# A change to a kernel

A Trainium2 kernel in raw Bass. Each change is traced through the code before it is run; then its result is given, and at the end why.

## The inputs

From the reference program:

~~~python
D_MODEL = 1024
BATCH = 1
SEQ = 256
DEPTH = 2
CHUNK = 64
EPS = 1e-6
F32 = jnp.float32
SC_WIDTH = 512
SC_KERNEL = 3
SSM_D_INNER = 1024
SSM_HEAD_DIM = 64
SSM_HEADS = SSM_D_INNER // SSM_HEAD_DIM
SSM_GROUPS = 4
SSM_STATE = 128
SSM_CONV = 4
SSM_CONV_DIM = SSM_D_INNER + 2 * SSM_GROUPS * SSM_STATE
GM_WIDTH = 512
GM_GROUPS = 4
GM_BLOCK = 128
GM_GROUP_DIM = GM_WIDTH // GM_GROUPS
POOL_WIDTH = 512
POOL_WINDOWS = (2, 4, 8, 16)
POOL_GROUP = POOL_WIDTH // len(POOL_WINDOWS)
N_BRANCH = 4
IN_A = 3 * SC_WIDTH
IN_B = SSM_D_INNER + SSM_CONV_DIM + SSM_HEADS
IN_C = 2 * GM_WIDTH
IN_D = POOL_WIDTH
IN_TOTAL = IN_A + IN_B + IN_C + IN_D
D_FF = 2816
N_EXPERTS = 8
TOP_K = 2
D_FF_EXPERT = 3584
N_DENSE = (DEPTH + 1) // 2
N_MOE = DEPTH // 2
kernel_name = "hybrid_parallel_gated_mixers_moe"
~~~

The reference program's inputs, by name, type and shape:

~~~text
x: float32 [1, 256, 1024]
norm1_g: float32 [2, 1024]
w_in: float32 [2, 1024, 6160]
w_gate: float32 [2, 1024, 4096]
sc_conv_w: float32 [2, 3, 512]
ssm_conv_w: float32 [2, 4, 2048]
ssm_conv_b: float32 [2, 2048]
ssm_dt_bias: float32 [2, 16]
ssm_a_log: float32 [2, 16]
ssm_d: float32 [2, 16]
ssm_norm_g: float32 [2, 1024]
gm_ln_g: float32 [2, 512]
gm_ln_b: float32 [2, 512]
gm_ws: float32 [2, 4, 128, 128]
gm_bias: float32 [2, 4, 128]
pool_map: float32 [2, 4, 128, 128]
pool_scale: float32 [2, 512]
w_br_a: float32 [2, 512, 1024]
w_br_b: float32 [2, 1024, 1024]
w_br_c: float32 [2, 512, 1024]
w_br_d: float32 [2, 512, 1024]
w_out: float32 [2, 1024, 1024]
norm2_g: float32 [2, 1024]
ffn_wg: float32 [1, 1024, 2816]
ffn_wu: float32 [1, 1024, 2816]
ffn_wd: float32 [1, 2816, 1024]
router_w: float32 [1, 1024, 8]
moe_wg: float32 [1, 8, 1024, 3584]
moe_wu: float32 [1, 8, 1024, 3584]
moe_wd: float32 [1, 8, 3584, 1024]
final_g: float32 [1024]
~~~

## The kernel

This version passes the check below. Parts that the changes do not touch are left out, as marked.

~~~python
from contextlib import ExitStack
import numpy as np
import concourse.bass as bass
from concourse import mybir
D = 1024
SEQ = 256
DEPTH = 2
P = 128
KT = D // P
TT = SEQ // P
UNIT = 2048
BLOCKS = UNIT // P
EPS = 1e-6
HEADS, HEAD_DIM, GROUPS = 16, 64, 4
SC_BLOCKS, XBC_BLOCKS, Z_BLOCKS = 4, 16, 8
D_FF, D_FFE, EXPERTS = 2816, 3584, 8
SC_K, SSM_K = 3, 4
FF_STEPS = D_FF // (2 * P)
CHUNK_F = 512
CHUNKS = D_FFE // CHUNK_F
ITEM_UNITS = 6 * CHUNKS
MAX_ITEMS = EXPERTS + (2 * SEQ) // (P + 1)
MIN_ITEMS = 2 * SEQ // P
RING = 3
AHEAD = 2
XBC, GU, GV, PD, A_H, A_B, A_C, ZB = 0, 16, 20, 24, 28, 32, 36, 40
N_PROJ = 48
IN_UNITS = N_PROJ // 2
EARLY = ("a", "c", "d")
EARLY_BLOCKS = len(EARLY) * (KT + 4)
EARLY_UNITS = KT * EARLY_BLOCKS // BLOCKS
B_UNITS = KT * KT // BLOCKS
OUT_UNITS = KT * KT // BLOCKS
U_EARLY = IN_UNITS
U_GB = U_EARLY + EARLY_UNITS
U_PB = U_GB + B_UNITS
U_OUT = U_PB + B_UNITS
MIX_UNITS = U_OUT + OUT_UNITS
FF_UNITS = 3 * FF_STEPS
RAW_E = 6
PLAN = (
# ... lines 42 to 47 left out
def early_event(layer, e):
    ends = [EARLY_BLOCKS * (n // 2) + (len(EARLY) * KT if n % 2 == 0 else EARLY_BLOCKS) for n in range(2 * KT)]
    own = [n for n in ends if n % BLOCKS]
    return ends[e], (own.index(ends[e]) + 1 + len(own) * layer if ends[e] % BLOCKS else None)
def columns(*parts):
    at, out = 0, {}
    for name, n in parts:
        out[name] = (at, at + n)
        at += n
    return out, at
PAR, N_PAR = columns(
    ("norm1", KT), ("norm2", KT), ("sc_w", SC_K * SC_BLOCKS), ("ssm_w", SSM_K * XBC_BLOCKS),
    ("ssm_b", XBC_BLOCKS), ("dt_bias", HEADS), ("a_log", HEADS), ("d_skip", 8), ("norm_g", 8),
    ("ln_g", 4), ("ln_b", 4), ("pool_scale", 4), ("w_dt", KT * HEADS), ("ws", 4 * P),
    ("gm_bias", 4 * P), ("pool_map", 4 * P))
PAR_FIRST = PAR["ws"][0]
CON, N_CON = columns(
    ("ident", P), ("upto", P), ("ones", P), ("after", P), ("iota", P), ("inv_count", 64),
    ("experts", EXPERTS), ("items", MAX_ITEMS * EXPERTS), ("eps", 1), ("moe_gain", KT), ("router", KT * EXPERTS))
def trunk(nc, x_in, par_in, con_in, fin_in, mix_w, ff_w, moe_w, out):
    f32, f32r, i32, u32 = mybir.dt.float32, mybir.dt.float32r, mybir.dt.int32, mybir.dt.uint32
    ACT, ALU, AX = mybir.ActivationFunctionType, mybir.AluOpType, mybir.AxisListType
    ds = bass.ds
    ctx = ExitStack()
    with ctx:
        def sb(name, shape, dt=f32):
            return ctx.enter_context(nc.sbuf_tensor(name, shape, dt))
        def sem(name):
            return ctx.enter_context(nc.semaphore(name))
# ... lines 77 to 80 left out
        with nc.sbuf_tensor("first_raw", [P, 2, UNIT], f32) as first_raw:
# ... lines 82 to 84 left out
        with nc.sbuf_tensor("proj_r", [P, N_PROJ, SEQ], f32r) as proj_r:
            pass
        proj = sb("proj", [P, N_PROJ, SEQ])
        with nc.sbuf_tensor("pool_tmp", [P, 24, SEQ], f32) as pool_tmp:
# ... lines 89 to 91 left out
        with nc.sbuf_tensor("tmp", [P, 16, SEQ], f32) as tmp:
# ... lines 93 to 103 left out
        ints = sb("ints", [P, 32], i32)
        PS = ctx.enter_context(nc.psum_tensor("psum", [P, 8, 512], f32))
        def bank(b, n=1):
            return PS[:, b:b + n, :].rearrange("p b n -> p (b n)")
        def tiles(ap, n=SEQ):
            return ap.rearrange("p (t n) -> p t n", n=n)
        def flat(ap):
            return ap.rearrange("p t n -> p (t n)")
        def P_(name, i=0, n=None):
            a, b = PAR[name]
            return par[:, a + i:(b if n is None else a + i + n)]
        def C_(name, i=0, n=None):
            a, b = CON[name]
            return con[:, a + i:(b if n is None else a + i + n)]
# ... lines 118 to 129 left out
        v_diag, v_mean = tmp[:, 8, :], tmp[:, 9, :]
        diag = scr[:, 0:SEQ]
        def gate_of(tile):
            at = 8 + 3 * (tile % 2)
            return tmp[:, at:at + 3, :]
        ff_g, ff_h = flat(proj[:, 40:42, :]), flat(proj[:, 42:44, :])
        pick_g = tiles(flat(proj[:, 44:45, :]), P)
        x_tok, x_gain = (flat(t).rearrange("p (t c) -> p t c", t=TT) for t in (sq, h))
        gain_row = scr[:, 0:D]
        ys_hi, ys_lo = flat(y_hi[:, 7:11, :]), flat(y_lo[:, 7:11, :])
        pickT = y_hi[:, 11, :]
        ssq, pre = small[:, 7, :, 0:2], small[:, 8, :, 0:1]
        std, rstd = small[:, 9, :, 0:1], small[:, 10, :, 0:1]
        gate_col = small[:, 11, 0, 0:1]
        spill = tiles(flat(proj[:, 40:48, :]), 512)
        hid_hi, hid_lo = y_hi[:, 0:2, :], y_lo[:, 0:2, :]
        tok_hi, tok_lo = (flat(t[:]).rearrange("p (t c) -> p t c", t=TT) for t in (yb_hi, yb_lo))
        xg_hi, xg_lo = (tiles(flat(t[:, 0:4, :]), P) for t in (y_hi, y_lo))
        hT_hi, hT_lo = (tiles(flat(t[:, 4:6, :]), P) for t in (y_hi, y_lo))
        pick = tiles(flat(y_hi[:, 6:7, :]), P)
        route = par[:, 0:1536]
        NT = EXPERTS
        at = [0]
        def table(*shape):
            n = int(np.prod(shape))
            ap = route[:, at[0]:at[0] + n]
            at[0] += n
            return ap.rearrange("p (a b) -> p a b", a=shape[0]) if len(shape) == 2 else ap
# ... lines 158 to 166 left out
        def home(v):
            return v + RING if v < RING else v % RAW_E
        def turn(v):
            n = home(v)
            return 1 if v < RING else (v - n) // RAW_E + (n >= RING)
        def raw_e(v):
            if v in outside:
                return outside[v]
            n = home(v)
            return raw[:, n, :] if n < RING else flat(proj[:, 8 * (n - RING):8 * (n - RING) + 8, :])
        raw_landed = [sem(f"raw_landed{i}") for i in range(RING)]
        raw_e_landed = [sem(f"raw_e_landed{i}") for i in range(RAW_E)]
        hi_done, lo_done, unit_used = sem("hi_done"), sem("lo_done"), sem("unit_used")
        x_loaded = [sem(f"x_loaded{i}") for i in range(2)]
        con_loaded, par_loaded, par_rest_loaded, row_loaded, stored = (
            sem(n) for n in ("con_loaded", "par_loaded", "par_rest_loaded", "row_loaded", "stored"))
        outside_landed = {v: sem(f"outside_landed{v}") for v in outside}
        dve_order, gp_order = sem("dve_order"), sem("gp_order")
        S = {n: sem(n) for n in (
            "sq_done", "sq_added", "norm_sum", "std_done", "diag_done", "rstd_ps", "h_done", "h_hi_done", "h_lo_done", "dt_sum", "dt_row", "dt_raw",
            "win_done", "gelu_done", "mean_sum", "dev_sq", "var_sum", "v_std", "v_diag", "v_rstd", "v_norm", "v_T", "v_T_sb",
            "ws_masked", "s_done", "pooled", "pool_out", "a_sc", "a_exp", "da_done", "masks_done", "dt_w", "dt_ln", "conv_acc", "conv_done",
            "z_done", "xs_T", "xdt_done", "cb_ps", "cb_done", "seg_in", "seg_done", "dec_exp", "score_done", "y_ps",
            "y_done", "yb_sq", "yb_sq_added", "yb_sum", "yb_std", "yb_diag", "yb_rstd", "ya_f", "ya_hi", "ya_lo", "yc_f",
            "yc_hi", "yc_lo", "yd_f", "yd_hi", "yd_lo", "yb_f", "yb_hi", "yb_lo", "early_ps", "gate_done", "early_added", "gate_b_done", "merge_done",
            "m_hi", "m_lo", "silu_done", "mult_done", "hid_done",
            "acc_zero", "ff_bank", "y_bank", "x_added", "xg_done", "xT_ps", "x_tok_done", "ssq_done", "pre_done",
            "tok_std", "rstd_done", "router_ps", "gap_exp", "gap_in", "sel_done",
            "pos_ps", "items_done", "tables_done", "zeros_done",
            "tok_hi_done", "tok_lo_done", "pick_done", "pick_g_done", "gather_ps", "pickT_ps", "pickT_done", "gate_col",
            "xg_hi_done", "xg_lo_done", "hT_ps", "hT_hi_done", "hT_lo_done", "esilu_done", "eh_done",
            "ys_hi_done", "ys_lo_done", "scatter_ps", "item_added", "end_ps", "end_added", "end_sq", "end_gain", "out_act", "out_dve")}
        PAIRS = KT // 2
        MOE_U = MIX_UNITS + FF_UNITS + MIX_UNITS
        def base_of(layer):
            return layer * (MIX_UNITS + FF_UNITS)
        def last_split(layer, u):
            return layer == DEPTH - 1 and u + AHEAD >= MIX_UNITS
        block = ctx.enter_context(nc.Block())
        @block.sync
        def _(sp):
            def load(src, first, j, i=0):
                u = first + j + RING * i
                sp.wait_ge(lo_done, u + 1)
                sp.dma_start(raw[:, (first + j) % RING, :], src).then_inc(raw_landed[(first + j) % RING], 16)
            for half in range(2):
                sp.dma_start(x[:, 4 * half:4 * half + 4, :], x_in[:, 4 * half:4 * half + 4, :]).then_inc(x_loaded[half], 16)
            sp.dma_start(con[:], con_in).then_inc(con_loaded, 16)
            for layer in range(DEPTH):
                if layer:
                    sp.wait_ge(S["yb_lo"], 2 * layer)
                    sp.wait_ge(S["h_done"], 2 * PAIRS * layer)
                sp.dma_start(par[:, :PAR_FIRST], par_in[layer, :, :PAR_FIRST]).then_inc(par_loaded, 16)
                for j in range(RING):
                    load(mix_w[layer, j, :, :], base_of(layer), j)
                sp.dma_start(par[:, PAR_FIRST:], par_in[layer, :, PAR_FIRST:]).then_inc(par_rest_loaded, 16)
                with sp.Fori(1, MIX_UNITS // RING) as i:
                    for j in range(RING):
# ... lines 225 to 229 left out
            def load_first(v):
                landed = outside_landed[v] if v in outside else raw_e_landed[home(v)]
                sp.dma_start(raw_e(v), moe_w[v, :, :]).then_inc(landed, 16)
            sp.wait_ge(S["yb_sum"], DEPTH)
            load_first(0)
            load_first(1)
            sp.wait_ge(S["yb_rstd"], DEPTH)
            sp.dma_start(gain_row, fin_in).then_inc(row_loaded, 16)
            sp.wait_ge(S["m_lo"], PAIRS * DEPTH)
            load_first(2)
            assert MOE_U % RING == 0
# ... lines 241 to 253 left out
            def load_e(unit, v, after):
                sp.wait_ge(lo_done, RING + MOE_U + after + 1)
                sp.dma_start(raw_e(v), moe_w[ds(unit, 1), :, :].rearrange("a p n -> (a p) n")).then_inc(raw_e_landed[v % RAW_E], 16)
# ... lines 257 to 280 left out
        def _(act):
            A = nc.scalar.activation
            def split(first, j, i=0):
                slot = (first + j) % RING
                u = first + j + RING * i
                act.wait_ge(raw_landed[slot], 16 * ((first + j) // RING + i + 1))
                act.wait_ge(unit_used, u + 1)
                A(hi[:, slot, :], raw[:, slot, :], ACT.Copy).then_inc(hi_done, 1)
            def used(u):
                act.wait_ge(unit_used, RING + u + 1)
            def norm(n):
                act.wait_ge(S["norm_sum"], n + 1)
                A(tiles(stat[:, 0:TT], 1), PS[:, 4:4 + TT, 0:1], ACT.Sqrt, bias=C_("eps"), scale=1.0 / D).then_inc(S["std_done"], 1)
                for q in range(PAIRS):
                    act.wait_ge(S["h_done"], PAIRS * n + q + 1)
                    A(flat(h_hi[:, 2 * q:2 * q + 2, :]), flat(h[:, 2 * q:2 * q + 2, :]), ACT.Copy).then_inc(S["h_hi_done"], 1)
            def split_e(v, item=0):
                if v in outside:
                    act.wait_ge(outside_landed[v], 16)
                else:
                    act.wait_ge(raw_e_landed[home(v)], 16 * (turn(v) + item * (ITEM_UNITS // RAW_E)))
                act.wait_ge(unit_used, MOE_U + v + item * ITEM_UNITS + 1)
                A(hi[:, v % RING, :], raw_e(v), ACT.Copy).then_inc(hi_done, 1)
# ... lines 304 to 419 left out
            def gathered(first):
                for half in range(2):
                    act.wait_ge(S["gather_ps"], first + half + 1)
                    for k in range(4 * half, 4 * half + 4):
                        last = A(xg_hi[:, k, :], bank(2 + half)[:, (k % 4) * P:(k % 4 + 1) * P], ACT.Copy, scale=C_("moe_gain", k, 1))
                    last.then_inc(S["xg_hi_done"], 1)
# ... lines 426 to 466 left out
            def tokens_in(half):
                for t in range(TT):
                    act.wait_ge(S["xT_ps"], TT * half + t + 1)
                    A(spill[:, 2 * half + t, :], bank(4 + 2 * t + half), ACT.Square, accum_out=ssq[:, t, half:half + 1]).then_inc(S["ssq_done"], 1)
            def tokens_kept(half):
                for t in range(TT):
                    A(x_tok[:, t, 512 * half:512 * half + 512], bank(4 + 2 * t + half), ACT.Copy).then_inc(S["x_tok_done"], 1)
# ... lines 474 to 517 left out
        def _(dve):
            V = nc.vector
            dve_n = [0]
            def link(ins):
                dve_n[0] += 1
                ins.then_inc(dve_order, 1)
                dve.wait_ge(dve_order, dve_n[0])
            def split(first, j, i=0):
                slot = (first + j) % RING
                dve.wait_ge(hi_done, first + j + RING * i + 1)
                V.tensor_tensor(lo[:, slot, :], raw[:, slot, :], hi[:, slot, :].bitcast(f32), ALU.subtract).then_inc(lo_done, 1)
            def rest(out_, whole, hi_part, signal):
                V.tensor_tensor(out_, whole, hi_part.bitcast(f32), ALU.subtract).then_inc(signal, 1)
            def squares(q):
                V.tensor_tensor(flat(sq[:, 2 * q:2 * q + 2, :]), flat(x[:, 2 * q:2 * q + 2, :]), flat(x[:, 2 * q:2 * q + 2, :]), ALU.mult)\
                    .then_inc(S["sq_done"], 1)
# ... lines 534 to 537 left out
                    last = V.tensor_scalar(diag[:, t * P:(t + 1) * P], C_("ident"), stat[:, t:t + 1], None, ALU.mult)
                last.then_inc(S["diag_done"], 1)
                dve.wait_ge(S["rstd_ps"], n + 1)
                def lows(q):
                    dve.wait_ge(S["h_hi_done"], PAIRS * n + q + 1)
                    rest(flat(h_lo[:, 2 * q:2 * q + 2, :]), flat(h[:, 2 * q:2 * q + 2, :]), flat(h_hi[:, 2 * q:2 * q + 2, :]), S["h_lo_done"])
# ... lines 544 to 550 left out
            def split_e(v, item=0):
                dve.wait_ge(hi_done, MOE_U + v + item * ITEM_UNITS + 1)
                V.tensor_tensor(lo[:, v % RING, :], raw_e(v), hi[:, v % RING, :].bitcast(f32), ALU.subtract).then_inc(lo_done, 1)
            def merged_low(layer, q):
                dve.wait_ge(S["m_hi"], PAIRS * layer + q + 1)
                rest(flat(h_lo[:, 2 * q:2 * q + 2, :]), flat(merged[:, 2 * q:2 * q + 2, :]), flat(h_hi[:, 2 * q:2 * q + 2, :]), S["m_lo"])
# ... lines 557 to 598 left out
            def into_experts(q):
                two = slice(2 * q, 2 * q + 2)
                V.tensor_tensor(flat(x[:, two, :]), flat(x[:, two, :]), bank(q), ALU.add).then_inc(S["x_added"], 1)
                dve.wait_ge(S["x_added"], q + 1)
                for k in (2 * q, 2 * q + 1):
                    last = V.tensor_scalar(h[:, k, :], x[:, k, :], C_("moe_gain", k, 1), None, ALU.mult)
                last.then_inc(S["xg_done"], 1)
            def added(q):
                link(V.tensor_tensor(flat(x[:, 2 * q:2 * q + 2, :]), flat(x[:, 2 * q:2 * q + 2, :]), bank(q), ALU.add))
                squares(q)
# ... lines 609 to 669 left out
                        last = V.tensor_scalar(v_diag[:, t * P:(t + 1) * P], C_("ident"), stat[:, t:t + 1], None, ALU.mult)
# ... lines 671 to 731 left out
                    V.tensor_tensor(tiles(scr[:], P), C_("ident").rearrange("p (a n) -> p a n", a=1).broadcast_to([P, n, P]),
                                    tiles(stat[:], 1).broadcast_to([P, n, P]), ALU.mult).then_inc(S["yb_diag"], 1)
# ... lines 734 to 769 left out
                    def hidden(i):
                        V.tensor_tensor(ff_h, ff_g, bank(5), ALU.mult).then_inc(S["mult_done"], 1)
                        dve.wait_ge(S["mult_done"], i + 1)
                        V.tensor_copy(flat(hid_hi), ff_h).then_inc(S["hid_done"], 1)
                        dve.wait_ge(S["hid_done"], 2 * i + 1)
                        rest(flat(hid_lo), ff_h, flat(hid_hi), S["hid_done"])
# ... lines 776 to 804 left out
                last = V.tensor_tensor(dst, C_("experts").rearrange("p (a b) -> p a b", a=1).broadcast_to([P, TT, NT]),
                                       place_f[:, :, n:n + 1].broadcast_to([P, TT, NT]), ALU.is_equal)
            link(last)
            V.tensor_tensor(chosen, first_e, other_e, ALU.add).then_inc(S["sel_done"], 1)
            dve.wait_ge(S["tok_std"], TT)
            V.reciprocal(rstd, std).then_inc(S["rstd_done"], 1)
            dve.wait_ge(S["sel_done"], 1)
            dve.wait_ge(S["pos_ps"], 1)
# ... lines 813 to 817 left out
            for t in range(TT):
                last = V.tensor_scalar(pick[:, t, :], C_("iota"), slot[:, t, 0:1], None, ALU.is_equal)
            last.then_inc(S["pick_done"], 1)
            dve.wait_ge(S["rstd_done"], 1)
            for half in range(2):
                for t in range(TT):
                    dve.wait_ge(S["tok_hi_done"], TT * half + t + 1)
                    some = slice(512 * half, 512 * half + 512)
                    V.scalar_tensor_tensor(tok_lo[:, t, some], bank(4 + 2 * t + half), rstd[:, t, :], tok_hi[:, t, some].bitcast(f32),
                                           ALU.mult, ALU.subtract).then_inc(S["tok_lo_done"], 1)
            def picks(item):
                for t in range(TT):
                    last = V.tensor_scalar(pick[:, t, :], C_("iota"), item_slot[:, t, ds(item, 1)], None, ALU.is_equal)
                last.then_inc(S["pick_done"], 1)
            def gathered(first):
                for half in range(2):
                    dve.wait_ge(S["xg_hi_done"], first + half + 1)
                    for k in range(4 * half, 4 * half + 4):
                        last = V.scalar_tensor_tensor(xg_lo[:, k, :], bank(2 + half)[:, (k % 4) * P:(k % 4 + 1) * P], C_("moe_gain", k, 1),
                                                      xg_hi[:, k, :].bitcast(f32), ALU.mult, ALU.subtract)
                    last.then_inc(S["xg_lo_done"], 1)
            def add_tokens(item, t):
                dve.wait_ge(S["scatter_ps"], TT * item + t + 1)
                V.tensor_tensor(x_tok[:, t, :], x_tok[:, t, :], bank(2, 2), ALU.add).then_inc(S["item_added"], 1)
            def gated(item, c):
                dve.wait_ge(S["esilu_done"], item * CHUNKS + c + 1)
                V.tensor_tensor(ff_h, ff_g, bank(5), ALU.mult).then_inc(S["eh_done"], 1)
            def body(item, final):
                v = 4
                for c in range(CHUNKS):
# ... lines 848 to 857 left out
                    if ahead:
                        for _ in range(3):
                            split_e(v + AHEAD, item)
                            v += 1
                        dve.wait_ge(unit_used, RING + MOE_U + v + item * ITEM_UNITS)
                        gated(item, c + 1)
                        if c == CHUNKS - 2 and not final:
                            gathered(2 * item + 2)
                    if c in (1, 2):
                        add_tokens(item, c - 1)
                    if c == 2:
                        dve.wait_ge(S["tables_done"], 1)
                        for t in range(TT):
                            last = V.tensor_scalar(pick_g[:, t, :], C_("iota"), item_slot[:, t, ds(item, 1)],
                                                   item_gate[:, t, ds(item, 1)], ALU.is_equal, ALU.mult)
                        last.then_inc(S["pick_g_done"], 1)
                    if c == 3:
                        dve.wait_ge(S["pickT_ps"], item + 1)
                        V.tensor_scalar(pickT, bank(7)[:, 0:SEQ], 0.0, None, ALU.is_gt).then_inc(S["pickT_done"], 1)
                        V.tensor_reduce(gate_col, bank(7)[:, 0:SEQ], AX.X, ALU.add).then_inc(S["gate_col"], 1)
                    if c == 4 and not final:
                        picks(item + 1)
                    for _ in range(2):
                        if final and v + AHEAD == ITEM_UNITS - 1:
                            pass
                        elif final and c == CHUNKS - 1:
                            if v == ITEM_UNITS - 2:
                                split_e(ITEM_UNITS - 1, item)
                        else:
                            split_e(v + AHEAD, item)
                        v += 1
            link(V.tensor_tensor(small[:, 5, :, 0:1], top[:, :, 1:2], top[:, :, 0:1], ALU.subtract))
            V.tensor_tensor(small[:, 5, :, 0:1], small[:, 5, :, 0:1], rstd, ALU.mult).then_inc(S["gap_in"], 1)
            gathered(0)
            split_e(2)
# ... lines 893 to 906 left out
            V.tensor_tensor(one_hot, C_("experts").rearrange("p (a b) -> p a b", a=1).broadcast_to([P, MAX_ITEMS, NT]),
                            tiles(expert_f, 1).broadcast_to([P, MAX_ITEMS, NT]), ALU.is_equal)
            link(V.memset(second, 0.0))
            link(V.tensor_tensor(second[:, 1:], expert_f[:, 1:], expert_f[:, :MAX_ITEMS - 1], ALU.is_equal))
            V.tensor_scalar(ints[:, 31:32], cum[:, NT - 1:NT], -1.0, None, ALU.add).then_inc(S["items_done"], 1)
            split_e(3)
            split_e(4)
# ... lines 914 to 922 left out
            for n in range(2):
                half = slice(512 * n, 512 * n + 512)
                dve.wait_ge(S["ys_hi_done"], last_item + 2 + n)
                V.scalar_tensor_tensor(ys_lo[:, half], bank(n), gate_col, ys_hi[:, half].bitcast(f32), ALU.mult, ALU.subtract)\
                    .then_inc(S["ys_lo_done"], 1)
                for t in range(TT):
                    dve.wait_ge(S["end_ps"], TT * n + t + 1)
                    V.tensor_tensor(x_tok[:, t, half], x_tok[:, t, half], bank((2, 6)[n] + t), ALU.add).then_inc(S["end_added"], 1)
                if n == 0:
                    dve.wait_ge(row_loaded, 16)
                    dve.wait_ge(S["end_sq"], TT)
                    V.tensor_scalar(pre, ssq[:, :, 0:1], 1.0 / D, EPS, ALU.mult, ALU.add).then_inc(S["pre_done"], 1)
                for t in range(TT):
                    dve.wait_ge(S["end_added"], TT * n + t + 1)
# ... lines 937 to 943 left out
        def _(gp):
            G = nc.gpsimd
            gp_n = [0]
            def link(ins):
                gp_n[0] += 1
                ins.then_inc(gp_order, 1)
                gp.wait_ge(gp_order, gp_n[0])
            def squares_added(n):
                for q in (1, 2):
                    gp.wait_ge(S["sq_done"], PAIRS * n + q + 1)
                    last = G.tensor_tensor(flat(sq[:, 0:2, :]), flat(sq[:, 0:2, :]), flat(sq[:, 2 * q:2 * q + 2, :]), ALU.add)
                    if q == 1:
                        link(last)
                last.then_inc(S["sq_added"], 1)
            pd = proj[:, PD:PD + 4, :]
            for layer in range(DEPTH):
                squares_added(2 * layer)
                gp.wait_ge(par_rest_loaded, 16 * (layer + 1))
                for n in range(4):
                    last = G.tensor_tensor(P_("ws", n * P, P), P_("ws", n * P, P), C_("upto"), ALU.mult)
                last.then_inc(S["ws_masked"], 1)
                gp.wait_ge(con_loaded, 16)
                gp.wait_ge(S["win_done"], IN_UNITS * layer + PD // 2 + 2)
                src, dst = pd, sums_a
                for step in range(4):
# ... lines 969 to 974 left out
                    src, dst = (sums_a, sums_b) if step % 2 == 0 else (sums_b, sums_a)
                gp.wait_ge(par_loaded, 16 * (layer + 1))
                gp.wait_ge(S["win_done"], IN_UNITS * layer + A_C // 2 + 2)
                a_h, a_b, a_c = (proj[:, n:n + 4, :] for n in (A_H, A_B, A_C))
                link(G.tensor_tensor(flat(a_h), flat(a_h), flat(a_c), ALU.mult))
# ... lines 980 to 988 left out
                G.tensor_tensor(flat(a_b), flat(a_b), flat(a_c), ALU.mult).then_inc(S["ya_f"], 1)
                gp.wait_ge(S["da_done"], layer + 1)
                gp.wait_ge(S["ya_lo"], layer + 1)
                up_and_ones = C_("upto", 0, 2 * P)
                for g in range(GROUPS):
                    if g:
                        gp.wait_ge(S["seg_done"], GROUPS * layer + g)
                    for part, da in enumerate((da_hi, da_lo)):
                        if g == 0 and part == 1:
                            gp.wait_ge(S["cb_ps"], GROUPS * (layer + 1))
                        for n in range(4):
                            head = slice(4 * g + n, 4 * g + n + 1)
                            G.tensor_scalar(seg_in0[part][:, n, :], up_and_ones, da[:, 0, head].bitcast(f32), None, ALU.mult)
                            last = G.tensor_scalar(seg_in1[part][:, n, :], C_("upto"), da[:, 1, head].bitcast(f32), None, ALU.mult)
                    last.then_inc(S["seg_in"], 1)
                gp.wait_ge(S["yb_sq"], layer + 1)
                pairs = y_sq.rearrange("p (g t) n -> p g t n", t=2)
                G.tensor_tensor(pairs[:, :, 0, :], pairs[:, :, 0, :], pairs[:, :, 1, :], ALU.add).then_inc(S["yb_sq_added"], 1)
                if layer == 0:
                    squares_added(2 * layer + 1)
            gp.wait_ge(S["m_lo"], PAIRS * DEPTH)
            G.memset(ys_hi.bitcast(f32), 0.0)
            G.memset(pickT.bitcast(f32), 0.0)
            G.memset(gate_col, 0.0).then_inc(S["zeros_done"], 1)
            gp.wait_ge(S["items_done"], 1)
            for t in range(TT):
                last = G.tensor_scalar(comb[:, t, :], first_e[:, t, :], g1[:, t, :], None, ALU.mult)
            link(last)
            for t in range(TT):
                last = G.tensor_scalar(other_e[:, t, :], other_e[:, t, :], g2[:, t, :], None, ALU.mult)
            link(last)
            link(G.tensor_tensor(comb, comb, other_e, ALU.add))
            link(G.tensor_scalar(second, second, -float(P), None, ALU.mult))
            for t in range(TT):
                for dst, of in ((item_slot, slot), (item_gate, comb)):
                    link(G.tensor_tensor(pickv, one_hot, of[:, t:t + 1, :].broadcast_to([P, MAX_ITEMS, NT]), ALU.mult))
                    for w in (4, 2):
                        link(G.tensor_tensor(pickv[:, :, 0:w], pickv[:, :, 0:w], pickv[:, :, w:2 * w], ALU.add))
                    link(G.tensor_tensor(tiles(dst[:, t, :], 1), pickv[:, :, 0:1], pickv[:, :, 1:2], ALU.add))
                link(G.tensor_tensor(item_slot[:, t, :], item_slot[:, t, :], second, ALU.add))
            gp.sem_inc(S["tables_done"], 1)
        @block.tensor
        def _(pe):
            def mm(o, a, b_, start, stop, **k):
                return nc.tensor.matmul(o, a, b_, start=start, stop=stop, skip_group_check=True, **k)
            def product(o, slot, blk, a_hi, a_lo, start, stop):
                w = slice(blk * P, (blk + 1) * P)
                mm(o, hi[:, slot, w], a_hi, start, False)
                mm(o, hi[:, slot, w], a_lo, False, False)
                return mm(o, lo[:, slot, w], a_hi, False, stop)
            def tile_pair(b_out, first, j, ready=None):
                for t in range(2):
                    for k in range(KT):
                        if ready and t == 0 and k % 2 == 0:
                            pe.wait_ge(ready[0], ready[1] + k // 2 + 1)
                        last = product(bank(b_out)[:, t * SEQ:(t + 1) * SEQ], (first + j) % RING, KT * t + k,
                                       h_hi[:, k, :], h_lo[:, k, :], k == 0, k == KT - 1)
                last.then_inc(unit_used, 1)
            def split_is(u):
                pe.wait_ge(lo_done, RING + u + 1)
            def norm_sums(n):
                for k in (0, 1, KT - 2, KT - 1):
                    if k == 0:
                        pe.wait_ge(S["sq_added"], n + 1)
                    elif k == KT - 2:
                        pe.wait_ge(S["sq_done"], PAIRS * (n + 1))
                    for t in range(TT):
                        last = mm(bank(4 + t)[:, 0:1], sq[:, k, t * P:(t + 1) * P], C_("ones", 0, 1), k == 0, k == KT - 1)
                last.then_inc(S["norm_sum"], 1)
                pe.wait_ge(S["diag_done"], n + 1)
                mm(bank(7)[:, 0:SEQ], C_("ones"), diag, True, True).then_inc(S["rstd_ps"], 1)
# ... lines 1060 to 1129 left out
            def tokens(q):
                pe.wait_ge(S["x_added"], q + 1)
                for t in range(TT):
                    for k in (2 * q, 2 * q + 1):
                        last = nc.tensor.transpose(bank(4 + 2 * t + k // 4)[:, (k % 4) * P:(k % 4 + 1) * P], x[:, k, t * P:(t + 1) * P], C_("ident"))
                    if q % 2:
                        last.then_inc(S["xT_ps"], 1)
            r_w = C_("router").rearrange("p (k n) -> p k n", k=KT)
            def routed(q):
                pe.wait_ge(S["xg_done"], max(q + 1, TT))
                for k in (2 * q, 2 * q + 1):
                    for t in range(TT):
                        last = mm(bank(t)[:, 0:EXPERTS], h[:, k, t * P:(t + 1) * P], r_w[:, k, :], k == 0, k == KT - 1)
                if q == PAIRS - 1:
                    last.then_inc(S["router_ps"], 1)
# ... lines 1145 to 1186 left out
                            last = nc.tensor.transpose(bank(4 + t)[:, n * P:(n + 1) * P], v_[:, n, t * P:(t + 1) * P], C_("ident"))
# ... lines 1188 to 1249 left out
            for layer in range(DEPTH):
# ... lines 1251 to 1259 left out
                if layer == 0:
                    f0 = MIX_UNITS
                    def down(j, final=False):
                        order = [(f, m) for f in range(2) for m in range(KT)]
                        if final:
                            order.sort(key=lambda fm: fm[1] // 2)
                        for n, (f, m) in enumerate(order):
                            last = product(bank(m // 2)[:, (m % 2) * SEQ:(m % 2 + 1) * SEQ], (f0 + j) % RING, f * KT + m,
                                           hid_hi[:, f, :], hid_lo[:, f, :], False, False)
                            if final and n in (3, 7, 11):
                                last.then_inc(S["ff_bank"], 1)
                        last.then_inc(unit_used, 1)
# ... lines 1272 to 1290 left out
            mm(bank(0)[:, 64:64 + TT * EXPERTS], C_("upto"), chosen, True, True)
            mm(bank(0)[:, 64 + TT * EXPERTS:64 + 2 * TT * EXPERTS], C_("ones"), chosen, True, True).then_inc(S["pos_ps"], 1)
            def split_e_is(v, item):
                pe.wait_ge(lo_done, RING + MOE_U + v + item * ITEM_UNITS + 1)
            def up(o, v, half, item=0):
                split_e_is(v, item)
                for k in range(4):
                    w, kk = slice(k * CHUNK_F, (k + 1) * CHUNK_F), 4 * half + k
                    mm(o, xg_hi[:, kk, :], hi[:, v % RING, w], kk == 0, False)
                    mm(o, xg_hi[:, kk, :], lo[:, v % RING, w], False, False)
                    last = mm(o, xg_lo[:, kk, :], hi[:, v % RING, w], False, kk == KT - 1)
                last.then_inc(unit_used, 1)
            def down(v, half, item, first, final=False):
                split_e_is(v, item)
                for f, n in ((0, 0), (1, 0), (0, 1), (1, 1)) if final else ((0, 0), (0, 1), (1, 0), (1, 1)):
                    w = slice(f * D + n * 512, f * D + (n + 1) * 512)
                    mm(bank(n), hT_hi[:, 2 * half + f, :], hi[:, v % RING, w], first and f == 0, False)
                    mm(bank(n), hT_hi[:, 2 * half + f, :], lo[:, v % RING, w], False, False)
                    last = mm(bank(n), hT_lo[:, 2 * half + f, :], hi[:, v % RING, w], False, False)
                    if final and (f, n) == (1, 0):
                        last.then_inc(S["y_bank"], 1)
                last.then_inc(unit_used, 1)
            def gather(item):
                pe.wait_ge(S["pick_done"], item + 1)
                for half in range(2):
                    for k in range(4 * half, 4 * half + 4):
                        o = bank(2 + half)[:, (k % 4) * P:(k % 4 + 1) * P]
                        for n, tok in enumerate((tok_hi, tok_lo)):
                            for t in range(TT):
                                last = mm(o, tok[:, t, k * P:(k + 1) * P], pick[:, t, :], n == 0 and t == 0, n == 1 and t == 1)
                    last.then_inc(S["gather_ps"], 1)
            def first_gather():
                pe.wait_ge(S["pick_done"], 1)
                pe.wait_ge(S["x_added"], PAIRS)
                for half in range(2):
                    pe.wait_ge(S["tok_hi_done"], TT * (half + 1))
                    for k in range(4 * half, 4 * half + 4):
                        for t in range(TT):
                            mm(bank(2 + half)[:, (k % 4) * P:(k % 4 + 1) * P], tok_hi[:, t, k * P:(k + 1) * P], pick[:, t, :],
                               k % 4 == 0 and t == 0, False)
                for half in range(2):
                    for t in range(TT):
                        pe.wait_ge(S["tok_lo_done"], TT * half + t + 1)
                        for k in range(4 * half, 4 * half + 4):
                            last = mm(bank(2 + half)[:, (k % 4) * P:(k % 4 + 1) * P], tok_lo[:, t, k * P:(k + 1) * P], pick[:, t, :],
                                      False, t == 1)
                    last.then_inc(S["gather_ps"], 1)
            def spread(o, t, n):
                one, half = slice(t * P, (t + 1) * P), slice(512 * n, 512 * n + 512)
                mm(o, pickT[:, one], ys_hi[:, half], True, False)
                return mm(o, pickT[:, one], ys_lo[:, half], False, True)
            def scatter(item, t):
                for n in range(2):
                    last = spread(bank(2 + n), t, n)
                last.then_inc(S["scatter_ps"], 1)
            def body(item, final):
                v = 4
                for c in range(CHUNKS):
# ... lines 1349 to 1356 left out
                        last = nc.tensor.transpose(bank(6)[:, f * P:(f + 1) * P], ff_h[:, f * P:(f + 1) * P], C_("ident"))
# ... lines 1358 to 1362 left out
                        up(bank(5), v + 2, 0, item)
                        up(bank(5), v + 3, 1, item)
                        v += 4
                    if c == 1:
                        scatter(item, 0)
                    if c == 2:
                        pe.wait_ge(S["item_added"], 2 * item + 1)
                        scatter(item, 1)
                    if c == 3:
                        pe.wait_ge(S["pick_g_done"], item + 1)
                        for t in range(TT):
                            last = nc.tensor.transpose(bank(7)[:, t * P:(t + 1) * P], pick_g[:, t, :], C_("ident"))
                        last.then_inc(S["pickT_ps"], 1)
                    if c == CHUNKS - 2 and not final:
                        pe.wait_ge(S["item_added"], 2 * item + 2)
                        gather(item + 1)
                    if c == 0:
                        pe.wait_ge(S["ys_lo_done"], item + 1)
                    pe.wait_ge(S["hT_lo_done"], item * CHUNKS + c + 1)
# ... lines 1382 to 1386 left out
            for v in range(4):
                if v < 2:
                    pe.wait_ge(S["xg_lo_done"], v + 1)
                if v == 0:
                    pe.wait_ge(S["x_tok_done"], 2 * TT)
                up(bank(4 + v // 2), v, v % 2)
            pe.wait_ge(S["items_done"], 1)
# ... lines 1394 to 1397 left out
            for n in range(2):
                pe.wait_ge(S["ys_lo_done"], last_item + 2 + n)
                for t in range(TT):
                    spread(bank((2, 6)[n] + t), t, n).then_inc(S["end_ps"], 1)
def blocks_of(w):
    k, n = w.shape
    return w.reshape(k // P, P, n // P, P).transpose(0, 2, 1, 3)
def units_of(blocks):
    a = np.asarray(blocks).reshape(-1, BLOCKS, P, P)
    return a.transpose(0, 2, 1, 3).reshape(-1, P, UNIT)
def by_output(w):
    return blocks_of(w).transpose(1, 0, 2, 3).reshape(-1, P, P)
def per_channel(v):
    return v.reshape(-1, P).T
def mixer_units(q, layer):
# ... lines 1413 to 1423 left out
    return np.concatenate([units_of(p) for p in parts])
def dense_units(q):
    g, u = (by_output(q[n][0]).reshape(-1, BLOCKS, P, P) for n in ("ffn_wg", "ffn_wu"))
    d = blocks_of(q["ffn_wd"][0]).reshape(-1, BLOCKS, P, P)
    seq = [g[0], u[0]]
    for f in range(FF_STEPS - 1):
        seq += [g[f + 1], d[f], u[f + 1]]
    return units_of(np.concatenate(seq + [d[-1]]))
def expert_units(q):
    def up(w):
        return w.reshape(EXPERTS, 2, 4, P, CHUNKS, CHUNK_F).transpose(0, 4, 1, 3, 2, 5).reshape(EXPERTS, CHUNKS, 2, P, UNIT)
    g, u = up(q["moe_wg"][0]), up(q["moe_wu"][0])
    d = q["moe_wd"][0].reshape(EXPERTS, CHUNKS, 2, 2, P, D).transpose(0, 1, 2, 4, 3, 5).reshape(EXPERTS, CHUNKS, 2, P, UNIT)
    out = np.empty((EXPERTS, ITEM_UNITS, P, UNIT), np.float32)
    out[:, 0:2], out[:, 2:4] = g[:, 0], u[:, 0]
    for c in range(CHUNKS - 1):
        at = 4 + 6 * c
        out[:, at:at + 2], out[:, at + 2:at + 4], out[:, at + 4:at + 6] = g[:, c + 1], u[:, c + 1], d[:, c]
    out[:, ITEM_UNITS - 2:] = d[:, CHUNKS - 1]
    return out.reshape(-1, P, UNIT)
def params(q, layer):
    def rows(v):
        return np.broadcast_to(v.reshape(1, -1), (P, v.size))
    w_dt = q["w_in"][layer][:, 3 * 512 + 3072:3 * 512 + 3072 + HEADS].reshape(KT, P, HEADS).transpose(1, 0, 2).reshape(P, -1)
    parts = [per_channel(q["norm1_g"][layer]), per_channel(q["norm2_g"][layer]), per_channel(q["sc_conv_w"][layer]),
             per_channel(q["ssm_conv_w"][layer]), per_channel(q["ssm_conv_b"][layer]), rows(q["ssm_dt_bias"][layer]),
             rows(q["ssm_a_log"][layer]), per_channel(np.repeat(q["ssm_d"][layer], HEAD_DIM)), per_channel(q["ssm_norm_g"][layer]),
             per_channel(q["gm_ln_g"][layer]), per_channel(q["gm_ln_b"][layer]), per_channel(q["pool_scale"][layer]), w_dt,
             q["gm_ws"][layer].transpose(2, 0, 1).reshape(P, -1), rows(q["gm_bias"][layer]),
             q["pool_map"][layer].transpose(1, 0, 2).reshape(P, -1)]
    return np.concatenate(parts, 1)
def constants(q):
    r = np.arange(P)
    f = lambda a: np.asarray(a, np.float32)
    inv = np.stack([1.0 / np.minimum(np.arange(1, 17), w) for w in (2, 4, 8, 16)])
    wide = lambda a: np.broadcast_to(f(a).reshape(1, -1), (P, np.size(a)))
    parts = [f(np.eye(P)), f(r[:, None] <= r[None, :]), f(np.ones((P, P))), f(r[:, None] > r[None, :]), wide(r), wide(inv),
             wide(np.arange(EXPERTS)), wide(np.repeat(np.arange(MAX_ITEMS), EXPERTS)), wide([EPS]), per_channel(q["norm2_g"][DEPTH - 1]),
             q["router_w"][0].reshape(KT, P, EXPERTS).transpose(1, 0, 2).reshape(P, -1)]
    return np.concatenate(parts, 1)
def kernel(**inputs):
    import concourse.bacc as bacc
    from concourse.bass_utils import run_bass_kernel_spmd
    q = {k: np.asarray(v) for k, v in inputs.items()}
    arrays = {
        "x_in": q["x"][0].T.reshape(KT, P, SEQ).transpose(1, 0, 2),
        "par_in": np.stack([params(q, layer) for layer in range(DEPTH)]),
        "con_in": constants(q),
        "fin_in": np.broadcast_to(q["final_g"].reshape(1, -1), (P, D)),
        "mix_w": np.stack([mixer_units(q, layer) for layer in range(DEPTH)]),
        "ff_w": dense_units(q),
        "moe_w": expert_units(q),
    }
    arrays = {k: np.ascontiguousarray(v) for k, v in arrays.items()}
    nc = bacc.Bacc("TRN2", target_bir_lowering=False, num_devices=1)
    aps = [nc.dram_tensor(k, a.shape, mybir.dt.from_np(a.dtype), kind="ExternalInput").ap() for k, a in arrays.items()]
    out = nc.dram_tensor("out", (P, TT, D), mybir.dt.float32, kind="ExternalOutput").ap()
    trunk(nc, *aps, out)
    r = run_bass_kernel_spmd(nc, [arrays], core_ids=[0])
    return r.results[0]["out"].transpose(1, 0, 2).reshape(1, SEQ, D)
~~~

## The check

Each version is built for the chip and then run in the instruction-level simulator with its race detector on. The run must end, and the outputs must be finite and agree with the reference within bounds. A version can fail by a data race, a semaphore race, a deadlock, NaN or inf, wrong values, a read of memory that it has not written, or a refusal by the build. The simulator fills memory that was never written with NaN and refuses most reads of bytes that still belong to an earlier tile. The race detector takes semaphore waits and drains, with what follows from them, as order. Queue order serves between TensorE's matmuls and transposes, except in the row-tile case below; on another engine it does not order a compute instruction's write after an earlier compute instruction's read, whatever the distance. It also counts as data races, when nothing orders them, two engines on one PSUM bank and 32-partition quadrant, reads included; two matmuls from different row tiles of one tiling mode into one bank and quadrant; and two Pool instructions in which different Q7 cores both read or both write the same 16 partitions, the cores being counted from each operand's start partition. A wait on an engine's compute instruction covers its earlier compute instructions. Most reads of SBUF or PSUM bytes last written under another tensor's name are refused, padding included.

## Change 1, to the kernel above

~~~diff
--- before.py
+++ after.py
@@ -63,8 +63,8 @@
 PAR_FIRST = PAR["ws"][0]
 CON, N_CON = columns(
     ("ident", P), ("upto", P), ("ones", P), ("after", P), ("iota", P), ("inv_count", 64),
-    ("experts", EXPERTS), ("items", MAX_ITEMS * EXPERTS), ("eps", 1), ("moe_gain", KT), ("router", KT * EXPERTS))
-def trunk(nc, x_in, par_in, con_in, fin_in, mix_w, ff_w, moe_w, out):
+    ("experts", EXPERTS), ("items", MAX_ITEMS * EXPERTS), ("eps", 1), ("tok_id", TT), ("moe_gain", KT), ("router", KT * EXPERTS))
+def trunk(nc, x_in, par_in, con_in, fin_in, mix_w, ff_w, moe_w, out, rows):
     f32, f32r, i32, u32 = mybir.dt.float32, mybir.dt.float32r, mybir.dt.int32, mybir.dt.uint32
     ACT, ALU, AX = mybir.ActivationFunctionType, mybir.AluOpType, mybir.AxisListType
     ds = bass.ds
@@ -136,6 +136,9 @@
         pick_g = tiles(flat(proj[:, 44:45, :]), P)
         x_tok, x_gain = (flat(t).rearrange("p (t c) -> p t c", t=TT) for t in (sq, h))
         gain_row = scr[:, 0:D]
+        rows_sb = flat(x[:]).rearrange("p (t c) -> p t c", t=TT)
+        xs = flat(tmp[:, 0:4, :])
+        row_id = ints[:, 24:25]
         ys_hi, ys_lo = flat(y_hi[:, 7:11, :]), flat(y_lo[:, 7:11, :])
         pickT = y_hi[:, 11, :]
         ssq, pre = small[:, 7, :, 0:2], small[:, 8, :, 0:1]
@@ -178,8 +181,8 @@
         raw_e_landed = [sem(f"raw_e_landed{i}") for i in range(RAW_E)]
         hi_done, lo_done, unit_used = sem("hi_done"), sem("lo_done"), sem("unit_used")
         x_loaded = [sem(f"x_loaded{i}") for i in range(2)]
-        con_loaded, par_loaded, par_rest_loaded, row_loaded, stored = (
-            sem(n) for n in ("con_loaded", "par_loaded", "par_rest_loaded", "row_loaded", "stored"))
+        con_loaded, par_loaded, par_rest_loaded, row_loaded, rows_stored, rows_landed, stored = (
+            sem(n) for n in ("con_loaded", "par_loaded", "par_rest_loaded", "row_loaded", "rows_stored", "rows_landed", "stored"))
         outside_landed = {v: sem(f"outside_landed{v}") for v in outside}
         dve_order, gp_order = sem("dve_order"), sem("gp_order")
         S = {n: sem(n) for n in (
@@ -193,7 +196,7 @@
             "acc_zero", "ff_bank", "y_bank", "x_added", "xg_done", "xT_ps", "x_tok_done", "ssq_done", "pre_done",
             "tok_std", "rstd_done", "router_ps", "gap_exp", "gap_in", "sel_done",
             "pos_ps", "items_done", "tables_done", "zeros_done",
-            "tok_hi_done", "tok_lo_done", "pick_done", "pick_g_done", "gather_ps", "pickT_ps", "pickT_done", "gate_col",
+            "tok_hi_done", "tok_lo_done", "pick_done", "pick_g_done", "gather_ps", "rows_done", "id_done", "rows_asked", "pickT_ps", "pickT_done", "gate_col",
             "xg_hi_done", "xg_lo_done", "hT_ps", "hT_hi_done", "hT_lo_done", "esilu_done", "eh_done",
             "ys_hi_done", "ys_lo_done", "scatter_ps", "item_added", "end_ps", "end_added", "end_sq", "end_gain", "out_act", "out_dve")}
         PAIRS = KT // 2
@@ -871,12 +874,14 @@
                             last = V.tensor_scalar(pick_g[:, t, :], C_("iota"), item_slot[:, t, ds(item, 1)],
                                                    item_gate[:, t, ds(item, 1)], ALU.is_equal, ALU.mult)
                         last.then_inc(S["pick_g_done"], 1)
+                        if not final:
+                            picks(item + 1)
                     if c == 3:
                         dve.wait_ge(S["pickT_ps"], item + 1)
+                        if not final:
+                            V.tensor_copy(row_id, bank(7)[:, SEQ:SEQ + 1]).then_inc(S["id_done"], 1)
                         V.tensor_scalar(pickT, bank(7)[:, 0:SEQ], 0.0, None, ALU.is_gt).then_inc(S["pickT_done"], 1)
                         V.tensor_reduce(gate_col, bank(7)[:, 0:SEQ], AX.X, ALU.add).then_inc(S["gate_col"], 1)
-                    if c == 4 and not final:
-                        picks(item + 1)
                     for _ in range(2):
                         if final and v + AHEAD == ITEM_UNITS - 1:
                             pass
@@ -1027,6 +1032,20 @@
                     link(G.tensor_tensor(tiles(dst[:, t, :], 1), pickv[:, :, 0:1], pickv[:, :, 1:2], ALU.add))
                 link(G.tensor_tensor(item_slot[:, t, :], item_slot[:, t, :], second, ALU.add))
             gp.sem_inc(S["tables_done"], 1)
+            gp.wait_ge(S["xT_ps"], 2 * TT)
+            gp.wait_ge(S["x_tok_done"], 2 * TT)
+            gp.wait_ge(S["rstd_done"], 1)
+            for t in range(TT):
+                G.tensor_scalar(rows_sb[:, t, :], x_tok[:, t, :], rstd[:, t, :], None, ALU.mult).then_inc(S["rows_done"], 1)
+                gp.wait_ge(S["rows_done"], t + 1)
+                gp.dma_start(rows[t * P:(t + 1) * P, :], rows_sb[:, t, :]).then_inc(rows_stored, 16)
+            gp.wait_ge(rows_stored, 16 * TT)
+            gp.wait_ge(S["tok_lo_done"], 2 * TT)
+            last_item = gp.value_load(ints[0:1, 31:32], min_val=MIN_ITEMS - 1, max_val=MAX_ITEMS - 1)
+            with gp.Fori(0, last_item) as item:
+                gp.wait_ge(S["id_done"], item + 1)
+                gp.sem_inc(S["rows_asked"], 1)
+                gp.indirect_dma_start(xs, None, rows, bass.IndirectOffsetOnAxis(ap=row_id.bitcast(u32), axis=0)).then_inc(rows_landed, 16)
         @block.tensor
         def _(pe):
             def mm(o, a, b_, start, stop, **k):
@@ -1311,13 +1330,10 @@
                         last.then_inc(S["y_bank"], 1)
                 last.then_inc(unit_used, 1)
             def gather(item):
-                pe.wait_ge(S["pick_done"], item + 1)
+                pe.wait_ge(rows_landed, 16 * item)
                 for half in range(2):
                     for k in range(4 * half, 4 * half + 4):
-                        o = bank(2 + half)[:, (k % 4) * P:(k % 4 + 1) * P]
-                        for n, tok in enumerate((tok_hi, tok_lo)):
-                            for t in range(TT):
-                                last = mm(o, tok[:, t, k * P:(k + 1) * P], pick[:, t, :], n == 0 and t == 0, n == 1 and t == 1)
+                        last = nc.tensor.transpose(bank(2 + half)[:, (k % 4) * P:(k % 4 + 1) * P], xs[:, k * P:(k + 1) * P], C_("ident"))
                     last.then_inc(S["gather_ps"], 1)
             def first_gather():
                 pe.wait_ge(S["pick_done"], 1)
@@ -1369,6 +1385,10 @@
                         pe.wait_ge(S["item_added"], 2 * item + 1)
                         scatter(item, 1)
                     if c == 3:
+                        if not final:
+                            pe.wait_ge(S["pick_done"], item + 2)
+                            for t in range(TT):
+                                mm(bank(7)[:, SEQ:SEQ + 1], pick[:, t, :].bitcast(f32), C_("tok_id", t, 1), t == 0, t == 1)
                         pe.wait_ge(S["pick_g_done"], item + 1)
                         for t in range(TT):
                             last = nc.tensor.transpose(bank(7)[:, t * P:(t + 1) * P], pick_g[:, t, :], C_("ident"))
@@ -1458,7 +1478,7 @@
     inv = np.stack([1.0 / np.minimum(np.arange(1, 17), w) for w in (2, 4, 8, 16)])
     wide = lambda a: np.broadcast_to(f(a).reshape(1, -1), (P, np.size(a)))
     parts = [f(np.eye(P)), f(r[:, None] <= r[None, :]), f(np.ones((P, P))), f(r[:, None] > r[None, :]), wide(r), wide(inv),
-             wide(np.arange(EXPERTS)), wide(np.repeat(np.arange(MAX_ITEMS), EXPERTS)), wide([EPS]), per_channel(q["norm2_g"][DEPTH - 1]),
+             wide(np.arange(EXPERTS)), wide(np.repeat(np.arange(MAX_ITEMS), EXPERTS)), wide([EPS]), f(np.stack([r, r + P], 1)), per_channel(q["norm2_g"][DEPTH - 1]),
              q["router_w"][0].reshape(KT, P, EXPERTS).transpose(1, 0, 2).reshape(P, -1)]
     return np.concatenate(parts, 1)
 def kernel(**inputs):
@@ -1478,6 +1498,7 @@
     nc = bacc.Bacc("TRN2", target_bir_lowering=False, num_devices=1)
     aps = [nc.dram_tensor(k, a.shape, mybir.dt.from_np(a.dtype), kind="ExternalInput").ap() for k, a in arrays.items()]
     out = nc.dram_tensor("out", (P, TT, D), mybir.dt.float32, kind="ExternalOutput").ap()
-    trunk(nc, *aps, out)
+    rows = nc.dram_tensor("token_rows", (SEQ, D), mybir.dt.float32, kind="Internal").ap()
+    trunk(nc, *aps, out, rows)
     r = run_bass_kernel_spmd(nc, [arrays], core_ids=[0])
     return r.results[0]["out"].transpose(1, 0, 2).reshape(1, SEQ, D)
~~~

### Trace

1. The hunks, in order.
- `CON` gains `("tok_id", TT)`, two columns between `eps` and `moe_gain`; `trunk` gains the argument `rows`.
- New views: `rows_sb` over `x`, `xs` over `tmp[:, 0:4, :]`, `row_id` = `ints[:, 24:25]`.
- New semaphores: `rows_stored`, `rows_landed`, and `S["rows_done"]`, `S["id_done"]`, `S["rows_asked"]`.
- DVE `body`: `picks(item + 1)` moves from c == 4 to c == 2; at c == 3 `row_id` is copied out of bank 7, column 256.
- Pool: after `tables_done`, it scales `x_tok` into `rows_sb`, stores that to DRAM `rows`, then loops an indirect DMA from `rows` into `xs`.
- PE `gather`: the wait on `pick_done` becomes one on `rows_landed`; 32 matmuls become 8 transposes of `xs`.
- PE `body`, c == 3: a wait on `pick_done` and two matmuls into bank 7, column 256.
- `constants` gains the `tok_id` array; `kernel` allocates `token_rows`.

2. The constants. `f(np.stack([r, r + P], 1))` has shape (128, 2) and stands between `[EPS]` and `norm2_g`, the same place as in `CON`. `C_("tok_id", t, 1)` is [128, 1] fp32 holding p + 128t. `tok_id` and the later `moe_gain` and `router` agree in both lists. Closed.

3. `xs` and `rows_sb` shapes. `tmp[:, 0:4, :]` flattens to 4 × 256 = 1024 columns. `x` is 8 × 256 = 2048, viewed as 2 × 1024. `rows` is (256, 1024), and each store moves [128, 1024]. The gather reads 128 row numbers of at most 255. Shapes agree.

4. Does Pool overwrite `x` while others still read it? PE reads `x` in `tokens(q)`, and `xT_ps` rises by one per t at q = 1 and q = 3, so to 4; `gp.wait_ge(S["xT_ps"], 2 * TT)` waits for 4. DVE reads `x` in `into_experts`, before `V.reciprocal(rstd, std).then_inc(S["rstd_done"], 1)` on the same queue, and a wait on an engine's compute instruction covers its earlier compute ones. `gp.wait_ge(S["rstd_done"], 1)` closes the printed readers. Whether an `outside` unit lies over these bytes is decided in left-out lines.

5. The reads of `x_tok` by Pool, from the write side. ACT writes it in `tokens_kept`, with `x_tok_done` reaching 4; `gp.wait_ge(S["x_tok_done"], 2 * TT)` covers that. Read after write is ordered.

6. Who writes `x_tok` next, and does that writer wait for Pool? The writer is DVE in `add_tokens`: `V.tensor_tensor(x_tok[:, t, :], x_tok[:, t, :], bank(2, 2), ALU.add).then_inc(S["item_added"], 1)`, reached by `if c in (1, 2): add_tokens(item, c - 1)`. `last_item` has a minimum of MIN_ITEMS - 1 = 3, so item 0 always goes through the non-final body.
- At item 0, c = 1, it writes `x_tok[:, 0, :]` after `scatter_ps` ≥ 1.
- At item 0, c = 2, it writes `x_tok[:, 1, :]` after `scatter_ps` ≥ 2.
PE gives `scatter_ps` from `scatter(0, 0)` at c = 1, and from `scatter(0, 1)` at c = 2 once `item_added` ≥ 1. Does that chain pass through Pool's reads?

7. Signals that follow Pool's reads in Pool's program order: `rows_done` is waited on only by `gp.wait_ge(S["rows_done"], t + 1)`; `rows_stored` only by Pool; `rows_asked` is incremented inside the loop and the diff adds no waiter for it. `rows_landed` is waited on by PE in `gather(item + 1)`, called at c == CHUNKS - 2 = 5, after both writes of item 0. `tables_done` does not serve: `gp.sem_inc(S["tables_done"], 1)` comes before the reads, and DVE waits on it at c == 2, after `add_tokens(0, 1)` in program order. `zeros_done` is earlier still. The new semaphore names occur only in diff lines, so a left-out line cannot wait on them.

8. Could the order run the other way, with Pool behind `add_tokens`? Pool's waits on other engines before the reads, from `m_lo` on, are `m_lo`, `items_done`, `xT_ps`, `x_tok_done` and `rstd_done`, all raised before the item loop on their engines. `id_done` comes from c == 3 of item 0 but is waited on after the reads. So nothing orders Pool's read of `x_tok[:, t, :]` against DVE's write of it, in either direction. In item 0 the addend is zero, because Pool zeroed `ys_hi` and `pickT`; the bytes written may be equal, but the access is still a write. The Trainium skill's architecture page says engines run in parallel, synchronise only through semaphores, and that unsynced concurrent access is a real hazard. This is a data race on SBUF.

9. Correction to weigh: may timing hide it? Pool has a long chain of linked table operations and two 1024-column passes, while DVE reaches c = 1 after a few units. The check's detector takes waits as order, so elapsed time supplies none.

10. `row_id` reuse. DVE writes it at c = 3 of item i + 1 after `pickT_ps` ≥ i + 2. PE gives that after `gather(i + 1)`, which waited `rows_landed` ≥ 16(i + 1), so the earlier indirect DMA has finished with `row_id`. The first read by Pool follows `id_done`. Closed.

11. `xs` reuse. The DMA of item i + 1 follows `id_done` ≥ i + 2, hence `pickT_ps` ≥ i + 2 on PE, which is behind the transposes of `gather(i + 1)`. One load is in flight at a time, so `rows_landed` at 16, 32, 48 is unambiguous. `rows_stored` is waited on only at its full total of 32, so the two stores may share it.

12. `pick` moved to c = 2. For item 0, `first_gather`'s reads precede `gather_ps`, which ACT's `gathered` waits on, and DVE waits on `xg_hi_done`. Later, the `tok_id` matmuls that read `pick` come before `pickT_ps`, on which DVE waits at c = 3. `pick_done` counts 1, then item + 2, matching PE's wait. Closed.

13. Bank 7. The two matmuls write column 256 with start on the first; the skill's PSUM page says that clears bits, not data, and the later transposes overwrite columns 0 to 255. DVE's bank reads of the previous item come before `picks` in DVE order, so `pick_done` ≥ item + 2 orders PE behind them. `row_id` is read after `pickT_ps`, which covers the earlier matmuls. Closed.

14. Banks 2 and 3 in the new `gather`. `pe.wait_ge(S["item_added"], 2 * item + 2)` stays in front of it, so DVE has read the scatter result. `C_("moe_gain")` is still applied by ACT and DVE afterwards, as for the old gather. Empty slots pick row 0, finite values.

15. Progress. Pool waits on DVE's `id_done`, DVE on PE's `pickT_ps`, PE on `pick_done`, which DVE has already issued at c = 2; then PE waits on the DMA at c = 5. No cycle shows.

16. Weighing. The values and counts hold together, and no illegal operand shows. Steps 6 to 8 leave Pool's `G.tensor_scalar(rows_sb[:, t, :], x_tok[:, t, :], ...)` unordered with `add_tokens(0, t)` on every schedule, since no other engine waits on a later Pool signal before c = 5. The forecast is a data race on `x_tok`.

Verdict before the run: it fails with a data race (chance of passing: 7 in 100).

### Result

The version failed with a data race.

~~~text
RaceCondition: Single-core race (core 0)
WRITE(proj) without proper synchronization with prior op READ(proj) which is Pool instruction #249, but this WRITE is only synchronized with Pool instructions through #224.
Prior Instruction I-4345 :  PL TensorScalarPtr wait:S[rstd_done]>=1 out=[dt.float32@x_set:[[2048, 128], [1, 1024]]] in=[dt.float32@proj_set+6144:[[12288, 128], [1, 1024]], dt.float32@small_set+320:[[384, 128], [1, 1]]] op0=AluOpType.mult reverse0=False op1=AluOpType.bypass reverse1=False apply_transpose=False is_tensor_scalar_addr=False is_scalar_tensor_tensor=False is_tensor_tensor_scan=False negate_second_output=False  update:S[rows_done]++1
Current Instruction I-3514 : DVE TensorTensor wait:S[scatter_ps]>=R[DVE_tmp_3511] out=[dt.float32@proj_set+6144:[[12288, 128], [1, 1024]]] in=[dt.float32@proj_set+6144:[[12288, 128], [1, 1024]], dt.float32@psum_set+1024:[[4096, 128], [1, 1024]]] op=AluOpType.add  update:S[item_added]++1
~~~

## Trying a fix

Steps 6 to 8 found it: Pool #249, updating `rows_done`, is the read of `x_tok` (`proj_set+6144`); the DVE write after `scatter_ps` in `add_tokens` is ordered only through Pool #224. The write must wait for that tile's `rows_done`.

~~~diff
--- before.py
+++ after.py
@@ -841,4 +841,5 @@
                     last.then_inc(S["xg_lo_done"], 1)
             def add_tokens(item, t):
+                dve.wait_ge(S["rows_done"], t + 1)
                 dve.wait_ge(S["scatter_ps"], TT * item + t + 1)
                 V.tensor_tensor(x_tok[:, t, :], x_tok[:, t, :], bank(2, 2), ALU.add).then_inc(S["item_added"], 1)
~~~

Each add now follows Pool's scaling of the same tile; in later items the count stays at 2, so the wait passes. Pool's printed waits before that scaling are all met without `add_tokens`, so no cycle appears. The second `rows_done` increment follows the first in order. Remaining risk: other users of `tmp[:, 0:4, :]`, `x` or `ints[:, 24:25]` in left-out lines, and the indirect load, which the first fault may have hidden. Chance of passing: 77 in 100.

The patched version passed the check.

The pass confirms that the added waits close the race and that no other fault shows in the simulator; it was not run on a chip. The patch cures the fault and keeps the whole change. In item 0 an add can no longer overlap Pool's table code or the scaling of its own tile; the add of tile 0 may still overlap the scaling of tile 1. The wait is repeated in every later item, where it already holds; one wait for `TT` after DVE raises `items_done` and before its item loop would order both tiles too. That form was not run, and the start of the loop is in left-out lines.

## Why change 1 failed

The rule is the check's: semaphore waits and drains, with what follows from them, order engines, and elapsed time does not. Before the change no printed Pool instruction read the tokens in `x_tok`; `squares_added` reads the same bytes as `sq`, but before `zeros_done`. So `add_tokens` had no later Pool signal to await; DVE's own `scatter_ps` wait concerned the PSUM banks it adds.

On a chip this pair likely does no harm. `pickT` stays zero until c = 3 of item 0, so item 0 adds zero, and item 1's adds follow `rows_landed`. PE's wait on the zeroing is left out.

The trace in hindsight. Steps 6 to 8 decided it and hold: the writer, its only wait, and the lack of any later Pool signal that another engine awaits before c = 5. Step 7's "`zeros_done` is earlier still" fits the message: the table code has 6 + 2 × 9 = 24 Pool compute instructions between that signal and the first read, so #224 is likely `G.memset(gate_col, 0.0)`.

Step 4 rests on left-out lines for where `into_experts` is called and for units over `x`. Step 11 did not ask who used `tmp[:, 0:4, :]` before the first DMA. The patched version keeps both and passes, which settles them for the simulator; likewise steps 10 to 15.

To carry over. When another engine gains a read of a buffer that is updated in place, look for a signal raised after that read which the next writer awaits, directly or through another engine's signal, before its first update; a signal raised before the read, such as `tables_done` here, does not order it.
